# A change to a kernel

A Trainium2 kernel in Tile for eight cores. Each change is traced through the code before it is run; then its result is given, and at the end why.

## The inputs

From the reference program:

~~~python
D_MODEL = 1024
BATCH = 1
SEQ = 256
DEPTH = 2
N_META = 16
EPS = 1e-6
GATE_CLAMP = 1.0 - 1e-6
CONV_DIM = D_MODEL // 2
CONV_K = 31
MLA_HEADS = D_MODEL // 128
Q_RANK = D_MODEL // 4
KV_RANK = D_MODEL // 8
NOPE_DIM = 64
ROPE_DIM = 32
V_DIM = 64
QK_DIM = NOPE_DIM + ROPE_DIM
ROPE_BASE = 10000.0
Q_BLOCK = 128
HGRN_HEADS = D_MODEL // 256
HGRN_DK = 128
HGRN_DV = (D_MODEL // 2) // HGRN_HEADS
HGRN_CHUNK = 64
D_FF = 4 * D_MODEL
N_BRANCH = 3
SPLIT_SIZES = (
    2 * CONV_DIM,
    Q_RANK,
    KV_RANK,
    ROPE_DIM,
    HGRN_HEADS * HGRN_DK,
    HGRN_HEADS * HGRN_DK,
    HGRN_HEADS * HGRN_DV,
    HGRN_HEADS * HGRN_DV,
    N_BRANCH * D_MODEL,
)
SPLIT_POINTS = tuple(int(s) for s in np.cumsum(SPLIT_SIZES)[:-1])
N_IN = int(sum(SPLIT_SIZES))
kernel_name = 'hybrid_conv_mla_hgrn2_block'
_drawn_inputs = setup_float32
def setup_float32(seed: int = 0) -> dict:
    key = jax.random.key(0)
    ks = iter(jax.random.split(key, 32))
    def nrm(shape, scale):
        return jax.random.normal(next(ks), shape, jnp.float32) * scale
    def gain(shape):
        return 1.0 + 0.1 * nrm(shape, 1.0)
    D = D_MODEL
    return {
        'x': nrm((BATCH, SEQ, D), 1.0),
        'meta': nrm((N_META, D), 1.0),
        'norm1_g': gain((DEPTH, D)),
        'w_in': nrm((DEPTH, D, N_IN), D ** -0.5),
        'conv_w': nrm((DEPTH, CONV_K, CONV_DIM), CONV_K ** -0.5),
        'conv_b': nrm((DEPTH, CONV_DIM), 0.02),
        'conv_ln_g': gain((DEPTH, CONV_DIM)),
        'conv_ln_b': nrm((DEPTH, CONV_DIM), 0.02),
        'w_conv_out': nrm((DEPTH, CONV_DIM, D), CONV_DIM ** -0.5),
        'q_a_norm_g': gain((DEPTH, Q_RANK)),
        'w_uq': nrm((DEPTH, Q_RANK, MLA_HEADS * QK_DIM), Q_RANK ** -0.5),
        'kv_a_norm_g': gain((DEPTH, KV_RANK)),
        'w_ukv': nrm((DEPTH, KV_RANK, MLA_HEADS * (NOPE_DIM + V_DIM)), KV_RANK ** -0.5),
        'q_norm_g': gain((DEPTH, QK_DIM)),
        'k_norm_g': gain((DEPTH, QK_DIM)),
        'w_attn_out': nrm((DEPTH, MLA_HEADS * V_DIM, D), (MLA_HEADS * V_DIM) ** -0.5),
        'hgrn_lb_logits': nrm((DEPTH, HGRN_HEADS * HGRN_DK), 1.0),
        'hgrn_norm_g': gain((DEPTH, HGRN_HEADS * HGRN_DV)),
        'w_hgrn_out': nrm((DEPTH, HGRN_HEADS * HGRN_DV, D), (HGRN_HEADS * HGRN_DV) ** -0.5),
        'w_out': nrm((DEPTH, D, D), D ** -0.5),
        'norm2_g': gain((DEPTH, D)),
        'w_ff1': nrm((DEPTH, D, D_FF), D ** -0.5),
        'w_ff2': nrm((DEPTH, D_FF, D), D_FF ** -0.5),
    }
def setup_float32(seed=0):
    import zlib
    import numpy as np
    out = dict(_drawn_inputs(seed))
    spreads = {}
    factors = {'conv_b': 3.347,
     'conv_ln_b': 6.706,
     'q_a_norm_g': 4.802,
     'kv_a_norm_g': 2.855,
     'q_norm_g': 4.829,
     'k_norm_g': 5.112}
    for name, (base, spread) in spreads.items():
        noise = np.random.default_rng([zlib.crc32(name.encode()), seed]).standard_normal(out[name].shape)
        drawn = base * np.exp(spread * noise) if base else spread * noise
        out[name] = jnp.asarray(drawn.astype(out[name].dtype))
    for name, factor in factors.items():
        out[name] = (out[name] * factor).astype(out[name].dtype)
    return out
def setup_inputs():
    return {k: jnp.asarray(v).astype(jnp.bfloat16) for k, v in setup_float32(0).items()}
~~~

## The kernel

This version passes the check below. Parts that the changes do not touch are left out, as marked.

~~~python
import math
import numpy as np
import ml_dtypes
from contextlib import ExitStack
from concourse import mybir
import concourse.bass as bass
A = mybir.AluOpType
AF = mybir.ActivationFunctionType
BF = mybir.dt.bfloat16
F32 = mybir.dt.float32
U8 = mybir.dt.uint8
AX = mybir.AxisListType.X
T = 272
NM = 16
EPS = 1e-6
CLAMP = 1.0 - 1e-6
ALL = ("core_a", "core_b", "hbm")
TILES = [(0, 16), (16, 128), (144, 128)]
def input_shard_spec():
    return {
        "w_ff1": (None, None, ALL),
        "w_ff2": (None, ALL, None),
# ... lines 23 to 36 left out
def _consts():
    bf = ml_dtypes.bfloat16
    q = np.arange(128)
    ident = np.eye(128)
    cmask = np.where(q[None, :] <= q[:, None], 0.0, -1e30)
    e2 = np.zeros((128, 64))
# ... lines 43 to 74 left out
    return {
        "ident": ident.astype(bf),
        "bfp": np.concatenate([cmask, e2, s2], 1).astype(bf),
        "hm": hm,
        "fp": fp,
    }
def kernel(tc, ins, outs):
    nc = tc.nc
    out = outs[0]
    G = [list(range(8))]
    V, S, P, PE, SP = nc.vector, nc.scalar, nc.gpsimd, nc.tensor, nc.sync
    es = ExitStack()
    with es:
# ... lines 88 to 92 left out
        def sb(name, shape, dt=BF, tag=None):
            if tag:
                return pool.tile(shape, dt, name=name, tag=tag)
            return pool.tile(shape, dt, name=name)
        def wt(name, shape, dt=BF, tag=None):
            if tag:
                return wk.tile([128, T], F32, name=name, tag=tag)
            return wk.tile(shape, dt, name=name)
        def ps(name, shape=(128, 512)):
            return psp.tile([128, 512], F32, name=name, tag="ps")
        def pt(name):
            return pst.tile([128, 1024], BF, name=name, tag="pt")
        pid = SP.partition_id()
        xt = sb("xt", [128, 2, 1024], tag="pffT")
        xm = sb("xm", [16, 1024])
# ... lines 108 to 111 left out
        def load_const(k):
            a = arrs[k]
            h = nc.inline_tensor(a, name="cst_" + k)
            dt = {np.dtype(np.uint8): U8, np.dtype(np.float32): F32}.get(a.dtype, BF)
            t = sb("c_" + k, list(a.shape), dt)
            SP.dma_start(out=t[:], in_=h.ap() if hasattr(h, "ap") and callable(h.ap) else h[:])
            cst[k] = t
        W = [dict(), dict()]
        def wcols(l, key, off, n, eng=SP):
            t = sb(f"{key}{l}", [128, 8, n], tag="w_" + key)
            eng.dma_start(out=t[:], in_=ins["w_in"][l, :, off if isinstance(off, slice) else bass.ds(off, n)].rearrange("(k p) c -> p k c", p=128))
            W[l][key] = t
        hh = pid // 2
        rowsA = sb("rowsA", [16, 128])
        rowsB = sb("rowsB", [32, 128])
        V.memset(rowsB[:], 0.0)
        cwr = sb("cwr", [16, 2, 2, 64])
        V.memset(cwr[:], 0.0)
        wa = sb("wa", [128, 8, 64])
        V.memset(wa[:, :, 48:64], 0.0)
        uqT = sb("uqT", [128, 2, 128], F32)
        ukvT = sb("ukvT", [128, 192], F32)
        V.memset(ukvT[:], 0.0)
        load_const("ident")
        SP.dma_start(out=rowsA[:], in_=ins["norm1_g"].rearrange("l (k p) -> (l k) p", p=128))
        ri = {}
        nrow = [0]
        def rows2(key, ap, n, m=1):
            r = nrow[0]
            SP.dma_start(out=rowsB[r : r + 2 * m, 0:n], in_=ap)
            for l in range(2):
                for j in range(m):
                    ri[f"{key}{j if m > 1 else ''}_{l}"] = r + m * l + j
            nrow[0] += 2 * m
        def wcols2(l, key, t, dst, off):
            SP.dma_start(out=dst, in_=ins["w_in"][l, :, off].rearrange("(k p) c -> p k c", p=128))
            W[l][key] = t
        def load_win(l):
            ds = bass.ds
            for o, off, n in ((0, 1024, 16), (16, 1152, 16), (32, 1280, 16), (48, 1408, 4)):
                wcols2(l, "wa", wa, wa[:, :, o : o + n], ds(pid * n + off, n))
            wcols(l, "hf", hh * 128 + 1952, 128)
            t = sb(f"cv{l}", [128, 8, 2, 2, 64], tag="w_cv")
            for j in (1, 0):
                wcols2(l, "cv", t, t[:, :, j, 0], ds(pid * 64 + 512 * j, 64))
            if l == 0:
                load_small()
            wcols(l, "hq", hh * 128 + 1440, 128)
            t = sb(f"hi{l}", [128, 8, 128], tag="w_hi")
            wcols2(l, "hi", t, t[:, :, 0:64], ds(pid * 64 + 2464, 64))
            wcols2(l, "hi", t, t[:, :, 64:128], ds((hh * 4 + 1 - pid) * 64 + 2464, 64))
            wcols(l, "hg", pid * 64 + 2976, 64)
        def load_small():
            SP.dma_start(out=cwr[:, :, 0, :], in_=ins["conv_w"][:, 0:31:2, :].rearrange("l i c -> i l c"))
            SP.dma_start(out=cwr[0:15, :, 1, :], in_=ins["conv_w"][:, 1:31:2, :].rearrange("l i c -> i l c"))
            load_const("bfp")
            rows2("cb", ins["conv_b"][:, :], 64)
            rows2("qn", ins["q_norm_g"][:, :], 96)
            rows2("kn", ins["k_norm_g"][:, :], 96)
            rows2("qa", ins["q_a_norm_g"].rearrange("l (k p) -> (l k) p", p=128), 128, 2)
            rows2("kva", ins["kv_a_norm_g"][:, :], 128)
            rows2("lng", ins["conv_ln_g"][:, :], 64)
            rows2("lnb", ins["conv_ln_b"][:, :], 64)
            rows2("hgn", ins["hgrn_norm_g"][:, :], 64)
            rows2("lb", ins["hgrn_lb_logits"][:, :], 128)
            rows2("g2", ins["norm2_g"][:, :], 128)
            ri["g1_1"] = nrow[0]
            SP.dma_start(out=rowsB[nrow[0] : nrow[0] + 1, :], in_=ins["norm1_g"][1:2, bass.ds(pid * 128, 128)])
            nrow[0] += 1
            t = sb("wuq", [128, 4, 96])
            SP.dma_start(out=t[:], in_=ins["w_uq"].rearrange("l (k p) c -> p (l k) c", p=128))
            W[0]["uq"], W[1]["uq"] = t[:, 0:2], t[:, 2:4]
            t = sb("wukv", [128, 2, 128])
            SP.dma_start(out=t[:], in_=ins["w_ukv"].rearrange("l p c -> p l c"))
            W[0]["ukv"], W[1]["ukv"] = t[:, 0], t[:, 1]
            load_const("fp")
            load_const("hm")
        hist = []
        def wdma(after=None, **kw):
            i = SP.dma_start(**kw)
            if after is not None:
                order(i, after)
            elif len(hist) >= 2:
                order(i, hist[-2])
            hist.append(i)
        def nm_of(i):
            i = getattr(i, "ins", i)
            return i.name
        def order(i, dep):
            tc.add_manual_dep(getattr(i, "ins", i), nm_of(dep), mybir.DependencyInfo(mybir.DependencyClass.Sync, mybir.DependencyReason.DATA), reason="throttle")
        def load_gates(l, after):
            for b in range(3):
                t = sb(f"gate{b}{l}", [128, 8, 128], tag=f"w_gate{b}")
                wdma(after if b == 0 else None, out=t[:], in_=ins["w_in"][l, :, bass.ds(pid * 128 + 3488 + 1024 * b, 128)].rearrange("(k p) c -> p k c", p=128))
                W[l][f"gate{b}"] = t
        def load_outs(l):
            for k in ("w_conv_out", "w_attn_out", "w_hgrn_out"):
                t = sb(f"{k}{l}", [128, 4, 128], tag="w_" + k)
                src = ins[k][l].rearrange("(r c p) n -> c r p n", r=8, c=4)
                for c in range(4):
                    wdma(out=t[:, c, :], in_=src[c])
                W[l][k] = t
            t = sb(f"wout{l}", [128, 8, 128], tag="w_wout")
            wdma(out=t[:], in_=ins["w_out"][l].rearrange("(k p) c -> p k c", p=128))
            W[l]["out"] = t
        def load_ff(l):
            t = sb(f"ff1{l}", [128, 8, 512], tag="w_ff1")
            for j in range(2):
                wdma(out=t[:, 4 * j : 4 * j + 4], in_=ins["w_ff1"][l, 512 * j : 512 * j + 512].rearrange("(k p) c -> p k c", p=128))
            W[l]["ff1"] = t
            t = sb(f"ff2{l}", [128, 4, 1024], tag="w_ff2")
            for j in range(2):
                wdma(out=t[:, 2 * j : 2 * j + 2], in_=ins["w_ff2"][l, 256 * j : 256 * j + 256].rearrange("(k p) c -> p k c", p=128))
            W[l]["ff2"] = t
        load_win(0)
        xo = sb("xo", [128, 2, 128])
        xom = sb("xom", [16, 128])
        SP.dma_start(out=xo[:], in_=ins["x"][0, :, bass.ds(pid * 128, 128)].rearrange("(t p) c -> p t c", p=128))
        SP.dma_start(out=xom[:], in_=ins["meta"][:, bass.ds(pid * 128, 128)])
        ident = cst["ident"]
        bfp, fpk = cst["bfp"], cst["fp"]
        cst["cmask"], cst["e2"] = bfp[:, 0:128], bfp[:, 128:192]
# ... lines 234 to 238 left out
        def const_col(name, v, dt=F32):
            t = sb(name, [128, 1], dt)
            P.memset(t[:], v)
            return t
# ... lines 243 to 245 left out
        S.preload_act_table_set("natural_log_exp_and_others")
        def sigm(dst, src, nm, n=128, tag=None):
            e = wt(nm + "E", [128, T], F32, tag or "sgE")
            if len(dst.shape) == 3:
                ev = e[0:n, 0 : dst.shape[1] * dst.shape[2]].rearrange("p (a b) -> p a b", a=dst.shape[1])
            else:
                ev = e[0:n, 0 : dst.shape[1]]
            S.activation(ev, src, AF.Exp, scale=-1.0)
            S.activation(ev, ev, AF.Ln, scale=2.0**-64, bias=c64[0:n])
            S.activation(dst, ev, AF.Exp, scale=-1.0, bias=n64[0:n])
        epsq = const_col("epsq", 96 * EPS * EPS)
        one = const_col("one", 1.0)
# ... lines 258 to 265 left out
        X = {}
        X["cst", 0] = sb("x_cst0", [16, T], F32)
        for k in ("cv", "at", "hg"):
            X[k, 0] = sb(f"x_{k}0", [128, 4, T])
        X["xa", 0] = sb("x_xa0", [128, 4, T], F32)
# ... lines 271 to 274 left out
        for k, _ in list(X):
            X[k, 1] = X[k, 0]
        X["ff", 0] = sb("x_ff0", [128, 8, T])
        X["x2", 0] = sb("x_x2", [128, 8, T])
        X["x2l", 0] = sb("x_x2l", [128, 8, T])
        X["s2", 0] = sb("x_s2", [8, T], F32)
        X["ff", 1] = sb("x_ff1", [128, 8, 2, 128])
        X["fin", 1] = sb("x_fin", [128, 2, 8, 128])
        bufs += list(X.values())[16:]
        keys = list(X)
        cc = es.enter_context(tc.collective(replica_groups=G, shared_outs=[b[:] for b in bufs], sems=len(keys)))
        sem = {k: cc.sems[i] for i, k in enumerate(keys)}
        def send(k, src, pat, a2a=False, **sizes):
            kw = dict(rearrange=pat) if a2a else dict(repeat=pat)
            if sizes:
                kw["sizes"] = sizes
            inc = cc.remote_dma_broadcast_einops(X[k][:], src, remote_sem=sem[k], **kw)
            cc.wait_inc(sem[k], inc, acquire=[X[k][:]])
        pr = pt("prowA")
        PE.transpose(pr[:, 0:16], rowsA[:, :], ident[0:16, 0:16])
        colsA = sb("colsA", [128, 16], F32)
        V.tensor_copy(colsA[:], pr[:, 0:16])
        cols = sb("cols", [128, 32], F32)
        swc = sb("swc", [128, 4], F32)
        def load_cols():
            pr = pt("prowB")
            PE.transpose(pr[:, 0:32], rowsB[:, :], ident[0:32, 0:32])
            V.tensor_copy(cols[:], pr[:, 0:32])
            r = ri["qn_0"]
            pw_ = ps("pswc")
            PE.matmul(pw_[:, 0:4], lhsT=swp, rhs=cols[0:96, r : r + 4], start=True, stop=True)
            V.tensor_copy(swc[:], pw_[:, 0:4])
        def col(key, n=128):
            return cols[0:n, ri[key] : ri[key] + 1]
        rtT = sb("rtT", [128, 2, T], F32)
        cdT = sb("cdT", [128, 16, 64])
        def prep(l):
            w = W[l]
            P.tensor_copy(w["cv"][:, :, :, 1, :], w["cv"][:, :, :, 0, :])
            p = pt(f"pcw{l}")
            PE.transpose(p[:, 0:16], cwr[:, l].rearrange("p a b -> p (a b)"), ident[0:16, 0:16])
            cwT = sb(f"cwT{l}", [128, 16])
            V.tensor_copy(cwT[:], p[:, 0:16])
            V.tensor_tensor(out=cdT[:], in0=cst["e2"].unsqueeze(1).to_broadcast([128, 16, 64]),
                            in1=cwT[:].unsqueeze(2).to_broadcast([128, 16, 64]), op=A.mult)
            w["cd"] = cdT
            for j in range(2):
                g_ = col(f"qa{j}_{l}")
                V.tensor_scalar(out=uqT[:, j, 0:96], in0=w["uq"][:, j], scalar1=g_, scalar2=None, op0=A.mult)
                V.tensor_scalar(out=uqT[:, j, 96:112], in0=w["uq"][:, j, 80:96], scalar1=g_, scalar2=None, op0=A.mult)
                V.tensor_scalar(out=uqT[:, j, 112:128], in0=w["uq"][:, j, 64:80], scalar1=g_, scalar2=None, op0=A.mult)
            w["uq"] = uqT
            V.tensor_scalar(out=ukvT[:, 0:64], in0=w["ukv"][:, 0:64], scalar1=col(f"kva_{l}"), scalar2=None, op0=A.mult)
            V.tensor_scalar(out=ukvT[:, 128:192], in0=w["ukv"][:, 64:128], scalar1=col(f"kva_{l}"), scalar2=None, op0=A.mult)
            w["ukv"] = ukvT
            for j, nm in enumerate(("q", "k")):
                P.tensor_scalar(out=rtT[:, j], in0=cst["cs"], scalar1=swc[:, 2 * j + l : 2 * j + l + 1], scalar2=None, op0=A.mult)
            w["rt"] = rtT
            if l == 0:
                w["kb"] = n64
            else:
                d = sb("lbd", [128, 1], F32)
                V.tensor_tensor(out=d[:], in0=col("lb_1"), in1=col("lb_0"), op=A.subtract)
                S.activation(d[:], d[:], AF.Exp)
                S.activation(d[:], d[:], AF.Ln, scale=2.0**-64, bias=c64[:])
                c = sb("kb1", [128, 1], F32)
                V.tensor_scalar(out=c[:], in0=d[:], scalar1=-1.0, scalar2=-128 * math.log(2.0), op0=A.mult, op1=A.add)
                w["kb"] = c
        Amat = sb("Amat", [128, 2, 128])
        AmatM = sb("AmatM", [16, 16])
        V.memset(Amat[:], 0.0)
        V.memset(AmatM[:], 0.0)
        bb = sb("bb", [128, 1 + T], F32)
        V.memset(bb[:, 0:1], 0.0)
        hp = sb("hp", [128, 30 + T])
        V.memset(hp[:], 0.0)
        q8 = sb("q8", [128, T]); k8 = sb("k8", [128, T]); q16 = sb("q16", [128, T]); k16 = sb("k16", [128, T])
        for t in (q8, k8, q16, k16):
            P.memset(t[:], 0.0)
        def rsqrt_bcast(name, src, n, scale, bias):
            l_ = wt(name + "_l", [128, T], F32, "rs_l")
            S.activation(l_[0:n], src, AF.Ln, scale=scale, bias=bias[0:n])
            r_ = wt(name + "_r", [128, T], F32)
            S.activation(r_[0:n], l_[0:n], AF.Exp, scale=-0.5)
            return r_
        def mm8(pout, wtile, csl, rhs, **kw):
            for k in range(8):
                PE.matmul(pout, lhsT=wtile[:, k, csl] if not isinstance(csl, tuple) else wtile[(slice(None), k) + csl], rhs=rhs[:, k], start=(k == 0), stop=(k == 7), **kw)
        wz = sb("wz", [128, 512])
        P.memset(wz[:], 0.0)
        wps = pwm.tile([128, 512], F32, name="wps")
        def warm(n):
            for _ in range(n):
                PE.matmul(wps[:], lhsT=wz[:, 0:128], rhs=wz[:], start=True, stop=True)
        def make_rs(pst_, nm):
            l_ = sb("rxl" + nm, [128, T], F32, tag="rxl")
            S.activation(l_[:], pst_[:, 0:T], AF.Ln, scale=1.0 / 1024, bias=eps[:])
            r_ = sb("rx" + nm, [128, T], F32, tag="rx")
            S.activation(r_[:], l_[:], AF.Exp, scale=-0.5)
            return r_, l_
        def emit_stat(key, xf, nm):
            sq = wt("sq_st", [128, T])
            S.activation(sq[:], xf[:], AF.Square)
            pss = ps("pss" + nm)
            PE.matmul(pss[0:1, 0:T], lhsT=onesb[:, 0:1], rhs=sq[:], start=True, stop=True)
            st = sb(nm, [1, T], F32, tag="st")
            S.activation(st[:], pss[0:1, 0:T], AF.Copy)
            send(key, st[:], "R p f -> S (R p) f")
        E8 = lambda ap: ap.rearrange("p (j e) -> p j e", e=8)
        b816 = lambda ap, n: ap.unsqueeze(2).to_broadcast([128, n, 8])
        def layer(l, xres, xh, xl, stats):
            w = W[l]
            pA_ = ps("pA_")
            for k in range(8):
                PE.matmul(pA_[0:64, 0:T], lhsT=w["wa"][:, k], rhs=xh[:, k], start=(k == 0), stop=False)
            rs, rsl, rsT = stats()
            nrsT = wt("nrsT", [128, 3], F32)
            V.tensor_scalar(out=nrsT[:, 1:3], in0=rsT[:, 1:3], scalar1=-1.0, scalar2=None, op0=A.mult)
            V.tensor_scalar(out=nrsT[0:16, 0:1], in0=rsT[0:16, 0:1], scalar1=-1.0, scalar2=None, op0=A.mult)
            pf = ps("pf")
            mm8(pf[:, 0:T], w["hf"], slice(0, 128), xh)
            uf = wt("uf", [128, T], F32, "fa")
            V.tensor_tensor(out=uf[:], in0=pf[:, 0:T], in1=rs[:], op=A.mult)
            for k in range(8):
                PE.matmul(pA_[0:64, 0:T], lhsT=w["wa"][:, k], rhs=xl[:, k], start=False, stop=(k == 7))
            ua = sb(f"ua{l}", [64, T], F32, tag="ua")
            i_ua = V.tensor_tensor(out=ua[:], in0=pA_[0:64, 0:T], in1=rs[0:64], op=A.mult)
            send(("xa", l), ua[:], "R (c p) f -> S (R p) c f", p=16)
            load_gates(l, i_ua)
            load_outs(l)
            load_ff(l)
            xa = X["xa", l]
            kk = wt("kk", [128, T], F32, "fd")
            S.activation(uf[:], uf[:], AF.Exp)
            S.activation(uf[:], uf[:], AF.Ln, scale=2.0**-64, bias=c64[:])
            S.activation(kk[:], uf[:], AF.Exp, scale=-1.0, bias=w["kb"][:])
            pg = ps("pg"); pa = ps("pa")
            for j, p_ in ((1, pg), (0, pa)):
                for k in range(8):
                    PE.matmul(p_[:, 0:T], lhsT=w["cv"][:, k, j].rearrange("p a b -> p (a b)"), rhs=xh[:, k], start=(k == 0), stop=(k == 7))
            ug = wt("ug", [128, T], F32, "fg")
            V.tensor_tensor(out=ug[:], in0=pg[:, 0:T], in1=rs[:], op=A.mult)
            kcl = wt("kcl", [128, T], F32, "fb")
            V.tensor_scalar(out=kcl[:], in0=kk[:], scalar1=CLAMP, scalar2=None, op0=A.min)
            lf = wt("lf", [128, T], F32, "fc")
            S.activation(lf[:], kcl[:], AF.Ln, scale=-1.0, bias=one[:])
            thg = wt("thg", [128, T], F32, "thg")
            sigm(thg[:], ug[:], "thg")
            V.tensor_tensor_scan(out=bb[:, 1 : 1 + T], data0=onesT[:], data1=lf[:], initial=0.0, op0=A.mult, op1=A.add)
            ar = wt("ar", [128, T], F32, "fh")
            V.tensor_tensor(out=ar[:], in0=pa[:, 0:T], in1=rs[:], op=A.mult)
            phq = ps("phq")
            mm8(phq[:, 0:T], w["hq"], slice(0, 128), xh)
            b3 = E8(bb[:, 1 : 1 + T])
            bs = E8(bb[:, 0:T])[:, :, 0]
            bm = b3[:, :, 3]
            be = b3[:, :, 7]
            d = wt("d", [128, T], F32, "fe")
            V.tensor_tensor(out=E8(d[:]), in0=b3, in1=b816(bm, 34), op=A.subtract)
            sm = wt("sm", [128, 2, 34], F32)
            V.tensor_tensor(out=sm[:, 0], in0=bm, in1=bs, op=A.subtract)
            V.tensor_tensor(out=sm[:, 1], in0=be, in1=bm, op=A.subtract)
            E1 = wt("E1", [128, T]); E2 = wt("E2", [128, T])
            em = wt("em", [128, 2, 34], F32)
            S.activation(em[:], sm[:], AF.Exp)
            S.activation(E2[:], d[:], AF.Exp, scale=-1.0)
            d2 = wt("d2", [128, T], F32, "ff")
            V.scalar_tensor_tensor(out=d2[:], in0=rsl[:], scalar=-0.5, in1=d[:], op0=A.mult, op1=A.add)
            S.activation(E1[:], d2[:], AF.Exp)
            V.tensor_tensor(out=hp[0:64, 30 : 30 + T], in0=thg[0:64], in1=ar[0:64], op=A.mult)
            V.tensor_tensor(out=hp[64:128, 29 : 29 + T], in0=thg[64:128], in1=ar[64:128], op=A.mult)
            a8 = wt("a8", [128, 34], F32)
            P.tensor_tensor(out=a8[:], in0=em[:, 0], in1=em[:, 1], op=A.mult)
            a82 = a8[:].rearrange("p (j e) -> p j e", e=2)
            f16 = wt("f16", [128, 2, 34], F32)
            f16v = f16[:].rearrange("p a (j e) -> p a j e", e=2)
            emv = em[:].rearrange("p a (j e) -> p a j e", e=2)
            P.tensor_copy(f16v[:, 0, :, 0], emv[:, 0, :, 0])
            P.tensor_tensor(out=f16v[:, 0, :, 1], in0=emv[:, 0, :, 1], in1=a82[:, :, 0], op=A.mult)
            P.tensor_copy(f16v[:, 1, :, 1], emv[:, 1, :, 1])
            P.tensor_tensor(out=f16v[:, 1, :, 0], in0=emv[:, 1, :, 0], in1=a82[:, :, 1], op=A.mult)
            a16 = wt("a16", [128, 17], F32)
            P.tensor_tensor(out=a16[:], in0=a82[:, :, 0], in1=a82[:, :, 1], op=A.mult)
            f32_ = wt("f32_", [128, 2, 34], F32)
            P.tensor_copy(f32_[:], f16[:])
            f32v = f32_[:, :, 2:34].rearrange("p a (c h e) -> p a c h e", h=2, e=2)
            f16w = f16[:, :, 2:34].rearrange("p a (c h e) -> p a c h e", h=2, e=2)
            a162 = a16[:, 1:17].rearrange("p (c h) -> p c h", h=2)
            P.tensor_tensor(out=f32v[:, 0, :, 1], in0=f16w[:, 0, :, 1], in1=a162[:, :, 0].unsqueeze(2).to_broadcast([128, 8, 2]), op=A.mult)
            P.tensor_tensor(out=f32v[:, 1, :, 0], in0=f16w[:, 1, :, 0], in1=a162[:, :, 1].unsqueeze(2).to_broadcast([128, 8, 2]), op=A.mult)
            a32 = wt("a32", [128, 8], F32)
            P.tensor_tensor(out=a32[:], in0=a162[:, :, 0], in1=a162[:, :, 1], op=A.mult)
            phi = ps("phi")
            phv = phi[:, 0:384].rearrange("p (t v) -> p t v", t=3)
            for i, (t0, n) in enumerate(TILES):
                for k in range(8):
                    PE.matmul(phv[0:n, i, :], lhsT=xh[:, k, t0 : t0 + n], rhs=w["hi"][:, k, :], start=(k == 0), stop=(k == 7))
            sqkv = wt("sqkv", [128, T])
            S.activation(sqkv[:], xa[:, 2], AF.Square)
            pm = ps("pmkv")
            PE.matmul(pm[:, 0:T], lhsT=onesb[:], rhs=sqkv[:], start=True, stop=True)
            pk = ps("pk")
            PE.matmul(pk[:, 0:T], lhsT=cst["sel"], rhs=xa[:, 3], start=True, stop=False)
            rkv = rsqrt_bcast("rkv", pm[:, 0:T], 128, 1.0 / 128, eps)
            ckvn = wt("ckvn", [128, T], F32, "ckvn")
            V.tensor_tensor(out=ckvn[:], in0=xa[:, 2], in1=rkv[:], op=A.mult)
            qt = wt("qt", [128, T]); kt = wt("kt", [128, T])
            V.tensor_tensor(out=kt[:], in0=kk[:], in1=E2[:], op=A.mult)
            V.tensor_tensor(out=qt[:], in0=phq[:, 0:T], in1=E1[:], op=A.mult)
# ... lines 484 to 491 left out
            for i in range(16):
                PE.matmul(pc[0:64, 0:T], lhsT=w["cd"][:, i], rhs=hp[:, 2 * i : 2 * i + T], start=(i == 0), stop=(i == 15))
            sqk = wt("sqk", [96, T])
            S.activation(sqk[:], pk[0:96, 0:T], AF.Square)
# ... lines 496 to 522 left out
            def v4(t):
                return t[:].rearrange("p (j h e) -> p j h e", h=2, e=8)
            def v5(t):
                return t[:, 16:T].rearrange("p (c h j e) -> p c h j e", h=2, j=2, e=8)
# ... lines 527 to 535 left out
            cstat = sb(f"cstat{l}", [2, T], F32, tag="cstat")
            S.activation(cstat[:], pcs[0:2, 0:T], AF.Copy)
            send(("cst", l), cstat[:], "R p f -> S (R p) f")
            vm = wt("vm", [128, 3, 64])
            mx = wt("mx", [128, 3], F32); nb = wt("nb", [128, 3], F32); rsum = wt("rsum", [128, 3], F32); rinv = wt("rinv", [128, 3], F32)
            pscs = []
            for i, (t0, n) in enumerate(TILES):
# ... lines 543 to 550 left out
                PE.matmul(sc, lhsT=qf[:, t0 : t0 + n], rhs=kf[:, 0:kn], start=True, stop=False)
                PE.matmul(psc[0:n, off + t0 : off + kn], lhsT=ident[0:n, 0:n], rhs=cst["cmask"][0:n, 0:n], start=False, stop=True)
                pscs.append(sc)
            def hmat(lev, qq, kq):
                pA = ps(f"pA{lev}")
                pAv = pA[:, 0:256].rearrange("p (a t) -> p a t", a=2)
                for a in range(2):
                    t0 = TILES[a + 1][0]
                    PE.matmul(pAv[:, a], lhsT=kq[:, t0 : t0 + 128], rhs=qq[:, t0 : t0 + 128], start=True, stop=True)
                if lev < 2:
                    PE.matmul(pA[0:16, 256:272], lhsT=kq[:, 0:16], rhs=qq[:, 0:16], start=True, stop=True)
                return pA, pAv
            def hcopy(lev, pA, pAv):
                if lev < 2:
                    V.copy_predicated(AmatM[:], cst["hm"][0:16, lev, 0, 0:16], pA[0:16, 256:272])
                V.copy_predicated(Amat[:], cst["hm"][:, lev], pAv)
# ... lines 567 to 579 left out
            for i, (t0, n) in enumerate(TILES):
                kn = t0 + n
                V.reciprocal(rinv[0:n, i : i + 1], rsum[0:n, i : i + 1])
                V.tensor_scalar(out=Pn[i][0:n, 0:kn], in0=Pn[i][0:n, 0:kn], scalar1=rinv[0:n, i : i + 1], scalar2=None, op0=A.mult)
            S.activation(vm[:, 1:3], pvv[:, 1:3], AF.Copy)
            S.activation(vm[0:16, 0], pvv[0:16, 0], AF.Copy)
            h1 = hmat(1, q8, k8)
            ppt = pt("ppt")
            for i, (t0, n) in enumerate(TILES):
                PE.transpose(ppt[0:16, t0 : t0 + n], Pn[i][0:n, 0:16], ident[0:n, 0:n])
            PE.transpose(ppt[:, 272:400], Pn[1][:, 16:144], ident[:])
            PE.transpose(ppt[:, 400:528], Pn[2][:, 16:144], ident[:])
            PE.transpose(ppt[:, 528:656], Pn[2][:, 144:272], ident[:])
            PT = wt("PT", [128, 656])
            V.tensor_copy(PT[0:16, 0:272], ppt[0:16, 0:272])
            S.activation(PT[:, 272:656], ppt[:, 272:656], AF.Copy)
            hcopy(1, *h1)
            k32 = k32t(l)
            phg = ps("phg")
            mm8(phg[0:64, 0:T], w["hg"], slice(0, 64), xh)
            po = ps("po")
            PE.matmul(po[0:64, 0:T], lhsT=vm[0:16, 0], rhs=PT[0:16, 0:272], start=True, stop=False)
            PE.matmul(po[0:64, 16:T], lhsT=vm[:, 1], rhs=PT[:, 272:528], start=False, stop=False)
            PE.matmul(po[0:64, 144:T], lhsT=vm[:, 2], rhs=PT[:, 528:656], start=False, stop=True)
            yb = sb(f"yb{l}", [64, T], tag="yb")
            S.activation(yb[:], po[0:64, 0:T], AF.Copy)
            send(("at", l), yb[:], "R (c p) f -> S (R p) c f", p=16)
            thv = sb(f"thv{l}", [128, 3, 128], F32, tag="thv")
# ... lines 608 to 619 left out
            h2 = hmat(2, q16, k16)
            pkT = pt("pkT")
            PE.transpose(pkT[0:16, 0:128], k32[:, 0:16], ident[:])
            PE.transpose(pkT[:, 128:256], k32[:, 16:144], ident[:])
            PE.transpose(pkT[:, 256:384], k32[:, 144:272], ident[:])
            kT = wt("kT", [128, 3, 128])
            S.activation(kT[:, 1:3], pkT[:, 128:384].rearrange("p (t k) -> p t k", t=2), AF.Copy)
            S.activation(kT[0:16, 0], pkT[0:16, 0:128], AF.Copy)
            pU = [ps(f"pU{j}") for j in range(4)]
            PE.matmul(pU[0][:, 256:384], lhsT=kT[0:16, 0], rhs=vv[0:16, 0], start=True, stop=True)
# ... lines 630 to 640 left out
            for j in range(7):
                V.scalar_tensor_tensor(out=St[:, j + 1], in0=St[:, j], scalar=a32[:, j : j + 1], in1=pU[j % 4][:, (j // 4) * 128 : (j // 4) * 128 + 128], op0=A.mult, op1=A.add)
                if j == 1:
                    V.tensor_tensor(out=uhg[0:64], in0=phg[0:64, 0:T], in1=rs[0:64], op=A.mult)
            tho = wt("tho", [64, T], F32)
            sigm(tho[:], uhg[0:64], "tho", 64, "sgE2")
            sg = wt("sg", [64, T], F32)
            P.tensor_tensor(out=sg[:], in0=tho[:], in1=uhg[0:64], op=A.mult)
# ... lines 649 to 670 left out
            def gate(b):
                pgt = ps(f"pgt{b}")
                mm8(pgt[:, 0:T], w[f"gate{b}"], slice(0, 128), xh)
                pgts.append(pgt)
            gate(1)
# ... lines 676 to 685 left out
            V.tensor_scalar(out=zc[0:64], in0=xn[0:64], scalar1=col(f"lng_{l}", 64), scalar2=col(f"lnb_{l}", 64), op0=A.mult, op1=A.add)
            thc = wt("thc", [64, T], F32, "ff")
            sigm(thc[0:64], zc[0:64], "thc", 64)
            ya = sb(f"ya{l}", [64, T], tag="ya")
            V.tensor_tensor(out=ya[:], in0=thc[0:64], in1=zc[0:64], op=A.mult)
            send(("cv", l), ya[:], "R (c p) f -> S (R p) c f", p=16)
            thG = [None] * 3
            gate(2)
            gate(0)
            def gsig(b, pgt):
                ug_ = wt(f"ugt{b}", [128, T], F32, ("fa", "fb", "fg")[b])
                V.tensor_tensor(out=ug_[:], in0=pgt[:, 0:T], in1=rs[:], op=A.mult)
                tg = wt(f"tg{b}", [128, T])
                sigm(tg[:], ug_[:], f"tg{b}", 128, "sgE" + str(b))
                thG[b] = tg
            for b, p_ in zip((1, 2, 0), pgts):
                gsig(b, p_)
            gy = [None] * 3
            names = (("w_conv_out", "cv"), ("w_attn_out", "at"), ("w_hgrn_out", "hg"))
            def ymm(b):
                py = ps(f"py{b}")
                wn, xn_ = names[b]
                for c in range(4):
                    PE.matmul(py[:, 0:T], lhsT=w[wn][:, c], rhs=X[xn_, l][:, c], start=(c == 0), stop=(c == 3))
                t_ = wt(f"gy{b}", [128, T], F32, ("fc", "fd", "fe")[b])
                V.tensor_tensor(out=t_[:], in0=thG[b][:], in1=py[:, 0:T], op=A.mult)
                gy[b] = t_
            ymm(1)
            warm(2)
            ymm(2)
            s01 = wt("s01", [128, T], F32, "fh")
            V.tensor_tensor(out=s01[:], in0=gy[1][:], in1=gy[2][:], op=A.add)
            warm(2)
            ymm(0)
            mix = sb(f"mix{l}", [128, T], tag="mix")
            V.tensor_tensor(out=mix[:], in0=s01[:], in1=gy[0][:], op=A.add)
            send(("mix", l), mix[:], "R p f -> S p R f")
            warm(8)
            pw = ps("pw")
            mm8(pw[:, 0:T], w["out"], slice(0, 128), X["mix", l])
            x1 = sb(f"xres1_{l}", [128, T], F32)
            V.tensor_tensor(out=x1[:], in0=pw[:, 0:T], in1=xres[:], op=A.add)
            x1g = sb(f"x1g{l}", [128, T], tag="x1g")
            i_x1 = V.tensor_scalar(out=x1g[:], in0=x1[:], scalar1=col(f"g2_{l}"), scalar2=None, op0=A.mult)
            send(("x1", l), x1g[:], "R p f -> S p R f")
            emit_stat(("s1", l), x1, f"st1{l}")
            warm(8)
            if l == 0:
                load_win(1)
            hid = wt("hid", [128, 4, T])
            for m in range(4):
                p1 = ps(f"pff{m}")
                mm8(p1[:, 0:T], w["ff1"], slice(m * 128, m * 128 + 128), X["x1", l])
                if m % 2:
                    rl = wt("rl", [128, T], F32, "fe")
                    S.activation(rl[:], p1[:, 0:T], AF.Relu)
                    S.activation(hid[:, m], rl[:], AF.Square)
                else:
                    rl = wt("rl", [128, T], F32, "ff")
                    V.tensor_scalar(out=rl[:], in0=p1[:, 0:T], scalar1=0.0, scalar2=None, op0=A.max)
                    V.tensor_tensor(out=hid[:, m], in0=rl[:], in1=rl[:], op=A.mult)
            if l == 0:
                pm2 = ps("pm2")
                PE.matmul(pm2[:, 0:T], lhsT=onesf[:], rhs=X["s1", l][:], start=True, stop=True)
                l2 = wt("l2", [128, T], F32, "fa"); r2 = wt("r2", [128, T], F32, "fb")
                S.activation(l2[:], pm2[:, 0:T], AF.Ln, scale=1.0 / 1024, bias=eps[:])
                S.activation(r2[:], l2[:], AF.Exp, scale=-1.0)
                pff = sb("pff0", [128, 8, T], tag="pff0")
                for o in range(8):
                    p2 = ps(f"pf2{o}")
                    for m in range(4):
                        PE.matmul(p2[:, 0:T], lhsT=w["ff2"][:, m, o * 128 : o * 128 + 128], rhs=hid[:, m], start=(m == 0), stop=(m == 3))
                    if o % 2:
                        S.activation(pff[:, o], p2[:, 0:T], AF.Copy)
                    else:
                        V.tensor_copy(pff[:, o], p2[:, 0:T])
                send(("ff", 0), pff[:], "R p S f -> S p R f", a2a=True)
                warm(8)
                psu = ps("psu")
                for r in range(8):
                    PE.matmul(psu[:, 0:T], lhsT=ident[:], rhs=X["ff", 0][:, r], start=(r == 0), stop=(r == 7))
                t5 = wt("t5", [128, T], F32, "fd")
                V.tensor_tensor(out=t5[:], in0=psu[:, 0:T], in1=r2[:], op=A.mult)
                x2 = sb("xres2", [128, T], F32)
                V.tensor_tensor(out=x2[:], in0=t5[:], in1=x1[:], op=A.add)
                x2g = sb("x2g", [128, T])
                V.tensor_scalar(out=x2g[:], in0=x2[:], scalar1=col("g1_1"), scalar2=None, op0=A.mult)
                send(("x2", 0), x2g[:], "R p f -> S p R f")
                x2l = sb("x2l", [128, T])
                V.scalar_tensor_tensor(out=x2l[:], in0=x2[:], scalar=col("g1_1"), in1=x2g[:], op0=A.mult, op1=A.subtract)
                emit_stat(("s2", 0), x2, "st2")
                send(("x2l", 0), x2l[:], "R p f -> S p R f")
                warm(8)
                return x2
            pm2 = ps("pm2")
            for j in range(2):
                PE.matmul(pm2[:, j : j + 1], lhsT=X["s1", l][:, 16 + j * 128 : 144 + j * 128], rhs=onesf[:, 0:1], start=True, stop=True)
            l2 = wt("l2", [128, T], F32, "fa"); r2 = wt("r2", [128, T], F32, "fb")
            S.activation(l2[:, 0:2], pm2[:, 0:2], AF.Ln, scale=1.0 / 1024, bias=eps[:])
            S.activation(r2[:, 0:2], l2[:, 0:2], AF.Exp, scale=-1.0)
            pff = sb("pffT", [128, 8, 2, 128], tag="pffT")
            for j in range(2):
                for hf_ in range(2):
                    p2 = ps(f"pT{j}{hf_}")
                    for m in range(4):
                        PE.matmul(p2[:], lhsT=hid[:, m, 16 + j * 128 : 144 + j * 128], rhs=w["ff2"][:, m, hf_ * 512 : hf_ * 512 + 512], start=(m == 0), stop=(m == 3))
                    src = p2[:].rearrange("p (s c) -> p s c", c=128)
                    if hf_:
                        S.activation(pff[:, 4:8, j], src, AF.Copy)
                    else:
                        V.tensor_copy(pff[:, 0:4, j], src)
            send(("ff", 1), pff[:], "R p S t c -> S p R t c", a2a=True)
            x1b = wt("x1b", [128, T])
            V.tensor_copy(x1b[:], x1[:])
            px = pt("px1T")
            for j in range(2):
                PE.transpose(px[:, j * 128 : j * 128 + 128], x1b[:, 16 + j * 128 : 144 + j * 128], ident[:])
            x1T = wt("x1T", [128, 2, 128], F32)
            V.tensor_copy(x1T[:], px[:, 0:256].rearrange("p (t c) -> p t c", t=2))
            warm(8)
            psu = ps("psu")
            for r in range(8):
                PE.matmul(psu[:, 0:256], lhsT=ident[:], rhs=X["ff", 1][:, r].rearrange("p t c -> p (t c)"), start=(r == 0), stop=(r == 7))
            fo = sb("fo", [128, 2, 128])
            for j in range(2):
                V.scalar_tensor_tensor(out=fo[:, j], in0=psu[:, j * 128 : j * 128 + 128], scalar=r2[:, j : j + 1], in1=x1T[:, j], op0=A.mult, op1=A.add)
            send(("fin", 1), fo[:], "R p t c -> S p t R c")
            SP.dma_start(out=out[0].rearrange("(t p) c -> p t c", p=128), in_=X["fin", 1][:].rearrange("p t r c -> p t (r c)"))
            return None
        kt32 = {}
        def k32t(l):
            if l not in kt32:
                kt32[l] = wt(f"k32", [128, T])
            return kt32[l]
        ET = mybir.EngineType
        with tc.manual_schedule(engines={ET.PE, ET.Pool, ET.Activation, ET.DVE}):
            ss = sb("ss0", [128, 3], F32)
            junk = sb("junk", [128, 1024])
            idf = sb("idf", [128, 128], F32)
            V.tensor_copy(idf[:], ident[:])
            xgh = sb("xgh", [128, 8, T])
            xgl = sb("xgl", [128, 8, T], tag="pff0")
            warm(6)
            S.activation(junk[:], xt[:, 0], AF.Square, accum_out=ss[:, 1:2])
            for k in range(8):
                p = psp.tile([128, 1024], BF, name=f"ptx{k}", tag="ps")
                PE.transpose(p[:, 0:16], xm[:, k * 128 : k * 128 + 128], ident[0:16, 0:16])
                for j in range(2):
                    PE.transpose(p[:, 16 + j * 128 : 144 + j * 128], xt[:, j, k * 128 : k * 128 + 128], ident[:])
                g = colsA[:, k : k + 1]
                if k % 2:
                    S.activation(xgh[:, k], p[:, 0:T], AF.Copy, scale=g)
                else:
                    V.tensor_scalar(out=xgh[:, k], in0=p[:, 0:T], scalar1=g, scalar2=None, op0=A.mult)
                V.scalar_tensor_tensor(out=xgl[:, k], in0=p[:, 0:T], scalar=g, in1=xgh[:, k], op0=A.mult, op1=A.subtract)
                if k == 3:
                    S.activation(junk[:], xt[:, 1], AF.Square, accum_out=ss[:, 2:3])
            S.activation(junk[0:16], xm[:], AF.Square, accum_out=ss[0:16, 0:1])
            def stats0():
                pss0 = ps("pss0")
                for j, (t0, n) in enumerate(TILES):
                    PE.matmul(pss0[:, t0 : t0 + n], lhsT=ss[0:n, j : j + 1].to_broadcast([n, 128]), rhs=idf[0:n, 0:n], start=True, stop=True)
                rs, rsl = make_rs(pss0, "0")
                rsT = wt("rsT0", [128, 3], F32)
                for sl, n in ((slice(1, 3), 128), (slice(0, 1), 16)):
                    S.activation(rsT[0:n, sl], ss[0:n, sl], AF.Ln, scale=1.0 / 1024, bias=eps[0:n])
                    S.activation(rsT[0:n, sl], rsT[0:n, sl], AF.Exp, scale=-0.5)
                load_cols()
                prep(0)
                return rs, rsl, rsT
            def stats1():
                pmx = ps("pmx")
                PE.matmul(pmx[:, 0:T], lhsT=onesf[:], rhs=X["s2", 0][:], start=True, stop=True)
                for i, (t0, n) in enumerate(TILES):
                    PE.matmul(pmx[0:n, 300 + i : 301 + i], lhsT=X["s2", 0][:, t0 : t0 + n], rhs=onesf[:, 0:1], start=True, stop=True)
                rs, rsl = make_rs(pmx, "1")
                rsT = wt("rsT1", [128, 3], F32)
                for sl, n in ((slice(1, 3), 128), (slice(0, 1), 16)):
                    S.activation(rsT[0:n, sl], pmx[0:n, 300 + sl.start : 300 + sl.stop], AF.Ln, scale=1.0 / 1024, bias=eps[0:n])
                    S.activation(rsT[0:n, sl], rsT[0:n, sl], AF.Exp, scale=-0.5)
                return rs, rsl, rsT
            xres = sb("xres0", [128, T], F32)
            p = pt("pxo")
            PE.transpose(p[:, 0:16], xom[:], ident[0:16, 0:16])
            for j in range(2):
                PE.transpose(p[:, 16 + j * 128 : 144 + j * 128], xo[:, j], ident[:])
            S.activation(xres[:], p[:, 0:T], AF.Copy)
            x2 = layer(0, xres, xgh, xgl, stats0)
            prep(1)
            layer(1, x2, X["x2", 0], X["x2l", 0], stats1)
~~~

## The check

Each version is built for the chip and then run in the instruction-level simulator with its race detector on. The run must end, and the outputs must be finite and agree with the reference within bounds. A version can fail by a data race, a semaphore race, a deadlock, NaN or inf, wrong values, a read of memory that it has not written, or a refusal by the build. The simulator fills memory that was never written with NaN and refuses most reads of bytes that still belong to an earlier tile. Tile gives a tile its slot at its first write; tiles of one tag take their slots in the order in which the code first writes them, while other ready work may be reordered; a deadlock over slots is found when the kernel is built. The race detector takes semaphore waits and drains, with what follows from them, as order. Queue order serves between TensorE's matmuls and transposes, except in the row-tile case below; on another engine it does not order a compute instruction's write after an earlier compute instruction's read, whatever the distance. It also counts as data races, when nothing orders them, two engines on one PSUM bank and 32-partition quadrant, reads included; two matmuls from different row tiles of one tiling mode into one bank and quadrant; and two Pool instructions in which different Q7 cores both read or both write the same 16 partitions, the cores being counted from each operand's start partition. A wait on an engine's compute instruction covers its earlier compute instructions. Most reads of SBUF or PSUM bytes last written under another tensor's name are refused, padding included.

## Change 1, to the kernel above

~~~diff
--- before.py
+++ after.py
@@ -151,9 +151,9 @@
             for o, off, n in ((0, 1024, 16), (16, 1152, 16), (32, 1280, 16), (48, 1408, 4)):
                 wcols2(l, "wa", wa, wa[:, :, o : o + n], ds(pid * n + off, n))
             wcols(l, "hf", hh * 128 + 1952, 128)
-            t = sb(f"cv{l}", [128, 8, 2, 2, 64], tag="w_cv")
+            t = sb(f"cv{l}", [128, 8, 2, 64], tag="w_cv")
             for j in (1, 0):
-                wcols2(l, "cv", t, t[:, :, j, 0], ds(pid * 64 + 512 * j, 64))
+                wcols2(l, "cv", t, t[:, :, j], ds(pid * 64 + 512 * j, 64))
             if l == 0:
                 load_small()
             wcols(l, "hq", hh * 128 + 1440, 128)
@@ -310,7 +310,6 @@
         cdT = sb("cdT", [128, 16, 64])
         def prep(l):
             w = W[l]
-            P.tensor_copy(w["cv"][:, :, :, 1, :], w["cv"][:, :, :, 0, :])
             p = pt(f"pcw{l}")
             PE.transpose(p[:, 0:16], cwr[:, l].rearrange("p a b -> p (a b)"), ident[0:16, 0:16])
             cwT = sb(f"cwT{l}", [128, 16])
@@ -411,18 +410,18 @@
             pg = ps("pg"); pa = ps("pa")
             for j, p_ in ((1, pg), (0, pa)):
                 for k in range(8):
-                    PE.matmul(p_[:, 0:T], lhsT=w["cv"][:, k, j].rearrange("p a b -> p (a b)"), rhs=xh[:, k], start=(k == 0), stop=(k == 7))
+                    PE.matmul(p_[0:64, 0:T], lhsT=w["cv"][:, k, j], rhs=xh[:, k], start=(k == 0), stop=(k == 7))
             ug = wt("ug", [128, T], F32, "fg")
-            V.tensor_tensor(out=ug[:], in0=pg[:, 0:T], in1=rs[:], op=A.mult)
+            V.tensor_tensor(out=ug[0:64], in0=pg[0:64, 0:T], in1=rs[0:64], op=A.mult)
             kcl = wt("kcl", [128, T], F32, "fb")
             V.tensor_scalar(out=kcl[:], in0=kk[:], scalar1=CLAMP, scalar2=None, op0=A.min)
             lf = wt("lf", [128, T], F32, "fc")
             S.activation(lf[:], kcl[:], AF.Ln, scale=-1.0, bias=one[:])
             thg = wt("thg", [128, T], F32, "thg")
-            sigm(thg[:], ug[:], "thg")
+            sigm(thg[0:64], ug[0:64], "thg", 64)
             V.tensor_tensor_scan(out=bb[:, 1 : 1 + T], data0=onesT[:], data1=lf[:], initial=0.0, op0=A.mult, op1=A.add)
             ar = wt("ar", [128, T], F32, "fh")
-            V.tensor_tensor(out=ar[:], in0=pa[:, 0:T], in1=rs[:], op=A.mult)
+            V.tensor_tensor(out=ar[0:64], in0=pa[0:64, 0:T], in1=rs[0:64], op=A.mult)
             phq = ps("phq")
             mm8(phq[:, 0:T], w["hq"], slice(0, 128), xh)
             b3 = E8(bb[:, 1 : 1 + T])
@@ -442,7 +441,7 @@
             V.scalar_tensor_tensor(out=d2[:], in0=rsl[:], scalar=-0.5, in1=d[:], op0=A.mult, op1=A.add)
             S.activation(E1[:], d2[:], AF.Exp)
             V.tensor_tensor(out=hp[0:64, 30 : 30 + T], in0=thg[0:64], in1=ar[0:64], op=A.mult)
-            V.tensor_tensor(out=hp[64:128, 29 : 29 + T], in0=thg[64:128], in1=ar[64:128], op=A.mult)
+            V.tensor_tensor(out=hp[64:128, 29 : 29 + T], in0=thg[0:64], in1=ar[0:64], op=A.mult)
             a8 = wt("a8", [128, 34], F32)
             P.tensor_tensor(out=a8[:], in0=em[:, 0], in1=em[:, 1], op=A.mult)
             a82 = a8[:].rearrange("p (j e) -> p j e", e=2)
@@ -721,6 +720,13 @@
             V.tensor_tensor(out=mix[:], in0=s01[:], in1=gy[0][:], op=A.add)
             send(("mix", l), mix[:], "R p f -> S p R f")
             warm(8)
+            if l == 0:
+                xres = sb("xres0", [128, T], F32)
+                p = pt("pxo")
+                PE.transpose(p[:, 0:16], xom[:], ident[0:16, 0:16])
+                for j in range(2):
+                    PE.transpose(p[:, 16 + j * 128 : 144 + j * 128], xo[:, j], ident[:])
+                S.activation(xres[:], p[:, 0:T], AF.Copy)
             pw = ps("pw")
             mm8(pw[:, 0:T], w["out"], slice(0, 128), X["mix", l])
             x1 = sb(f"xres1_{l}", [128, T], F32)
@@ -760,6 +766,7 @@
                     else:
                         V.tensor_copy(pff[:, o], p2[:, 0:T])
                 send(("ff", 0), pff[:], "R p S f -> S p R f", a2a=True)
+                prep(1)
                 warm(8)
                 psu = ps("psu")
                 for r in range(8):
@@ -818,7 +825,7 @@
                 kt32[l] = wt(f"k32", [128, T])
             return kt32[l]
         ET = mybir.EngineType
-        with tc.manual_schedule(engines={ET.PE, ET.Pool, ET.Activation, ET.DVE}):
+        with tc.manual_schedule(engines={ET.PE, ET.Pool}):
             ss = sb("ss0", [128, 3], F32)
             junk = sb("junk", [128, 1024])
             idf = sb("idf", [128, 128], F32)
@@ -864,12 +871,5 @@
                     S.activation(rsT[0:n, sl], pmx[0:n, 300 + sl.start : 300 + sl.stop], AF.Ln, scale=1.0 / 1024, bias=eps[0:n])
                     S.activation(rsT[0:n, sl], rsT[0:n, sl], AF.Exp, scale=-0.5)
                 return rs, rsl, rsT
-            xres = sb("xres0", [128, T], F32)
-            p = pt("pxo")
-            PE.transpose(p[:, 0:16], xom[:], ident[0:16, 0:16])
-            for j in range(2):
-                PE.transpose(p[:, 16 + j * 128 : 144 + j * 128], xo[:, j], ident[:])
-            S.activation(xres[:], p[:, 0:T], AF.Copy)
-            x2 = layer(0, xres, xgh, xgl, stats0)
-            prep(1)
+            x2 = layer(0, None, xgh, xgl, stats0)
             layer(1, x2, X["x2", 0], X["x2l", 0], stats1)
~~~

### Trace

1. Hunks in order.
 - `load_win`: the `w_cv` tile goes from [128,8,2,2,64] to [128,8,2,64]; two DMAs fill `t[:, :, j]`.
 - `prep`: the Pool copy that duplicated the cv columns goes.
 - `layer`: `pg`/`pa`, `ug`, `thg` and `ar` are handled on rows 0:64 only.
 - `hp[64:128, 29:...]` now takes its inputs from rows 0:64.
 - `xres0` and `pxo` (tag "pt") move to after the mix send, under `l == 0`.
 - `prep(1)` moves to after the `ff` send.
 - `manual_schedule` drops Activation and DVE.
 - The call becomes `layer(0, None, ...)`.

2. Weight shape. Each DMA source, `w_in[l, :, off]` as `p k c`, is [128,8,64]; the destination `t[:, :, j]` is [128,8,64]. j=1 fills the gate columns at `pid*64+512`, j=0 the columns at `pid*64`. Both halves are written before the matmuls read `w["cv"][:, k, j]`, a [128,64] stationary operand. The bytes per partition fall from 4096 to 2048. Every byte read has a DMA writer under the same tile name, so the lost Pool copy leaves no hole.

3. Matmul. For k=0, 3 and 7, `p_[0:64, 0:T]` is written with start only at k=0 and stop only at k=7. T=272 fp32 is 1088 bytes, inside one 2 KiB bank. `pg` and `pa` are separate tiles and hence separate banks. M=64 writes quadrants 0 and 1; `first_mm` clears those bits, and the readers take only `pg[0:64]` and `pa[0:64]`. Does anything printed read rows 64:128 of them? The `ug` and `ar` lines both stop at 64. Closed by those slices.

4. `sigm(thg[0:64], ug[0:64], "thg", 64)`: `dst.shape` has two dims, so `ev = e[0:64, 0:272]`, and the biases are `c64[0:64]` and `n64[0:64]`. All three ACTIVATEs agree on 64 rows. `thg` is then read at 0:64 in both hp multiplies. No printed line reads the unwritten upper half of `ug`, `thg` or `ar`. Some layer lines (484-491, 496-522, 527-535) are left out; nothing printed shows them using these names.

5. The shifted write. `hp[64:128, 29:301] = thg[0:64]*ar[0:64]`. Can a Vector instruction write other partitions than it reads? Both SBUF inputs start at partition 0, the same quadrant, so the two-input hang in the Trainium skill's VectorE page does not apply. That page also tracks the last input's start quadrant and the last output's start quadrant separately, which treats the two as independent. The counts are 64 and 64, and starts 0 and 64 are quadrant starts. Values: previously rows 64:128 of `thg` and `ar` came from the duplicated weight columns and equalled rows 0:64; `rs` is a broadcast over partitions, as made by `make_rs`. So the numbers are identical. Column 301 of the upper rows stays at the `V.memset(hp[:], 0.0)` value, as before. The last conv trip, i=15, reads `hp[:, 30:302]`, which fits in 302 columns.

6. Moved `xres`. `layer(0, None, ...)` passes None; is `xres` read before assignment? The only printed use is `in1=xres[:]` for `x1`, after the new block. For l=1 the branch is skipped and the argument `x2` is used. `xo` and `xom` are untagged tiles, loaded once by SP, so no later tile takes their slots. `pxo` takes a "pt" slot in its new code position. `pkT`, the latest earlier printed "pt" tile, has its printed ACT readers before this block. One transpose of 16 columns plus two of 128 fill columns 0:272, all that ACT reads. The later position leaves every read column written.

7. Moved `prep(1)`. It overwrites `cdT`, `uqT`, `ukvT` and `rtT`, all shared with layer 0. Layer 0's conv matmuls on `w["cd"]` are earlier in code; so is the attention part, whose uses are partly left out. Tile records the write-after-read dependences, and code order puts the readers first. `W[1]["uq"]` and `W[1]["ukv"]` come from `load_small`; `swc` and `cols` from `load_cols` in `stats0`. `w["kb"]` is set before layer 1 begins. `w = W[l]` inside `prep` is local, so the rest of layer 0 keeps `W[0]`. With the copy gone, Pool's only work in `prep(1)` is the two `rtT` scalings, both starting at partition 0, so each Q7 core keeps its own 16 partitions. Closed.

8. Free ACT and DVE queues. Can a slot cycle arise? PE keeps code order; tiles of one tag are first written in code order. Take the earliest unissued instruction: holders of its tag's slots are earlier tiles. The moved blocks only use untagged tiles and "pt". `rl` alternates "ff" (DVE, m=0,2) and "fe" (ACT, m=1,3), and each tag keeps its own order: m=2 waits for m=0's readers, which need nothing later. The wk tags (`fa` to `fh`) keep their code order, and in the printed lines each such tile's last reader stands before its tag's next first write, so there the earliest instruction can proceed once its earlier readers have issued. No cycle is found.

9. Does dropping the fixed order expose a cross-core overwrite? `X[k,1]` is `X[k,0]` for several keys. A peer's layer-1 `xa` send reads `X["x2l",0]`, sent by every core. The printed uses of layer 0's `xa`, `cv`, `at`, `hg`, `mix` and `x1` on ACT, DVE and PE feed `mix`, then `x1`, `hid`, `pff` and `x2`; `X["s1",0]` feeds `r2`, which feeds `x2`. Thus the ordering is carried by data rather than by queue position. The readers of `cst` lie in left-out lines, but the statistics serve the `ya` path. Semaphores are one per key, and neither the order of `send` calls nor the increments changes.

10. Throttle edges: `order(i, i_ua)` is a Sync dependence on a DVE instruction, and `hist[-2]` lies earlier among SP DMAs. `i_ua` depends on `pA_` and `rs`, neither of which waits for gate loads. The printed activation functions stay within Exp, Ln, Square, Copy and Relu; reordering can affect table loads only through the build's own placement, which puts a load before an activation that needs one. Neither gives a fault.

11. Weighing. No certain fault is met. The riskiest new access is the write into `hp[64:128]` from inputs at partition 0, closed by both inputs slicing `[0:64]` with equal counts and a quadrant-aligned start. The wider risk is the freed ACT/DVE order, closed by recorded dependences and per-tag first-write order. The forecast is a pass.

Verdict before the run: it passes the check (chance of passing: 77 in 100).

### Result

The version passed the check.

## Why change 1 passed

A near version was refused by the build:

~~~text
AssertionError: matmul: the stationary operand (lhsT) lowers to [[1024, 128], [0, 2], [1, 64]], which must be a [K, M] pattern with exactly one free dimension (got 3 dims including the partition dim); slice or rearrange lhsT so its free dims merge (the compiler back end: "RHS AP can only have one free dimension")
~~~

From that version to this one:

~~~diff
--- before.py
+++ after.py
@@ -411,7 +411,7 @@
             for j, p_ in ((1, pg), (0, pa)):
                 for k in range(8):
-                    PE.matmul(p_[:, 0:T], lhsT=w["cv"][:, k, j].unsqueeze(1).to_broadcast([128, 2, 64]), rhs=xh[:, k], start=(k == 0), stop=(k == 7))
+                    PE.matmul(p_[0:64, 0:T], lhsT=w["cv"][:, k, j], rhs=xh[:, k], start=(k == 0), stop=(k == 7))
             ug = wt("ug", [128, T], F32, "fg")
-            V.tensor_tensor(out=ug[:], in0=pg[:, 0:T], in1=rs[:], op=A.mult)
+            V.tensor_tensor(out=ug[0:64], in0=pg[0:64, 0:T], in1=rs[0:64], op=A.mult)
             kcl = wt("kcl", [128, T], F32, "fb")
             V.tensor_scalar(out=kcl[:], in0=kk[:], scalar1=CLAMP, scalar2=None, op0=A.min)
@@ -419,8 +419,8 @@
             S.activation(lf[:], kcl[:], AF.Ln, scale=-1.0, bias=one[:])
             thg = wt("thg", [128, T], F32, "thg")
-            sigm(thg[:], ug[:], "thg")
+            sigm(thg[0:64], ug[0:64], "thg", 64)
             V.tensor_tensor_scan(out=bb[:, 1 : 1 + T], data0=onesT[:], data1=lf[:], initial=0.0, op0=A.mult, op1=A.add)
             ar = wt("ar", [128, T], F32, "fh")
-            V.tensor_tensor(out=ar[:], in0=pa[:, 0:T], in1=rs[:], op=A.mult)
+            V.tensor_tensor(out=ar[0:64], in0=pa[0:64, 0:T], in1=rs[0:64], op=A.mult)
             phq = ps("phq")
             mm8(phq[:, 0:T], w["hq"], slice(0, 128), xh)
@@ -442,5 +442,5 @@
             S.activation(E1[:], d2[:], AF.Exp)
             V.tensor_tensor(out=hp[0:64, 30 : 30 + T], in0=thg[0:64], in1=ar[0:64], op=A.mult)
-            V.tensor_tensor(out=hp[64:128, 29 : 29 + T], in0=thg[64:128], in1=ar[64:128], op=A.mult)
+            V.tensor_tensor(out=hp[64:128, 29 : 29 + T], in0=thg[0:64], in1=ar[0:64], op=A.mult)
             a8 = wt("a8", [128, 34], F32)
             P.tensor_tensor(out=a8[:], in0=em[:, 0], in1=em[:, 1], op=A.mult)
~~~

The change drops the Pool copy that doubled the cv columns, so something else must fill rows 64:128 of `hp`. The easiest place to break is the stationary operand. The tile is now [128, 8, 2, 64], and `lhsT=w["cv"][:, k, j]` has one free dimension of 64 elements, so the matmul is legal and writes `p_[0:64, 0:T]`.

The near version kept a 128-row output by broadcasting the weights: `w["cv"][:, k, j].unsqueeze(1).to_broadcast([128, 2, 64])`. Its operand lowered to `[[1024, 128], [0, 2], [1, 64]]`. The step-0 dimension cannot merge with the 64 columns, and the message gives the rule: exactly one free dimension.

This version duplicates later, on VectorE: `hp[64:128, 29 : 29 + T]` takes `thg[0:64]` and `ar[0:64]`. Both inputs start at partition 0, so the cross-quadrant pair that the Trainium skill's VectorE page warns of does not arise; only the output starts at 64. `ug`, `thg` and `ar` are written and read on rows 0:64 alone, so no unwritten row is read in the printed lines.

The moved `xres0` block precedes `in1=xres[:]`, and `prep(1)` still precedes layer 1.

On a chip. No chip run of this version is shown, and a pass in the simulator leaves that open.

The trace in hindsight. The forecast was right. Steps 2 to 5 decided it: a [128,64] operand, 64 rows throughout, and both `hp` inputs at partition 0. No step stated the one-free-dimension rule.

Step 9 is false at "A peer's layer-1 `xa` send reads `X["x2l",0]`": `send(("xa", l), ua[:], ...)` reads `ua`, which depends on `X["x2l",0]` through `pA_`.

Steps 4, 7 and 9 lean on left-out lines. Step 8's freedom from a slot cycle was partly argued without those lines; the pass settles it for the build, and settles the races in the simulator.

To carry over. When duplicated weight columns are removed, check that each matmul's stationary operand still lowers to one free dimension, then that every later reader of the narrower result stays within the written rows, and that a reader with two SBUF inputs takes both from the same start partition.
